# A change to a kernel

A Trainium2 kernel in raw Bass. Each change is traced through the code before it is run; then its result is given, and at the end why.

## The inputs

From the reference program:

~~~python
D_MODEL = 1024
BATCH = 1
SEQ = 256
DEPTH = 4
N_MIXERS = 3
EPS = 1e-6
N_NORMS = 6
D_FF = 2816
CONV_W = 3
ATT_HEADS = 16
ATT_HD = 64
DILATION_PAIRS = ((128, 1), (512, 4), (2048, 16))
N_GROUPS = len(DILATION_PAIRS)
ATT_BLOCK = 128
ROPE_THETA = 500000.0
ROT_DIM = ATT_HD // 4
ML_HEADS = 4
ML_DQK = 128
ML_DV = D_MODEL // ML_HEADS
ML_CHUNK = 64
ML_PROJ = 2 * ML_HEADS * ML_DQK + 2 * ML_HEADS * ML_DV + 2 * ML_HEADS
N_CONV_LAYERS = (DEPTH + 2) // 3
N_ATTN_LAYERS = (DEPTH + 1) // 3
N_MLSTM_LAYERS = DEPTH // 3
kernel_name = "hybrid_conv_dilattn_mlstm_macaron"
_drawn_inputs = setup_inputs
def setup_inputs(seed: int = 0) -> dict:
    key = jax.random.key(seed)
    ks = jax.random.split(key, 18)
    D = D_MODEL
    def w(k, shape, fan_in):
        return jax.random.normal(k, shape, jnp.float32) * fan_in ** -0.5
    return {
        "x": jax.random.normal(ks[0], (BATCH, SEQ, D), jnp.float32),
        "norm_g": 1.0 + 0.05 * jax.random.normal(ks[1], (DEPTH, N_NORMS, D), jnp.float32),
        "ffn1_wg": w(ks[2], (DEPTH, D, D_FF), D),
        "ffn1_wu": w(ks[3], (DEPTH, D, D_FF), D),
        "ffn1_wd": w(ks[4], (DEPTH, D_FF, D), D_FF),
        "ffn2_wg": w(ks[5], (DEPTH, D, D_FF), D),
        "ffn2_wu": w(ks[6], (DEPTH, D, D_FF), D),
        "ffn2_wd": w(ks[7], (DEPTH, D_FF, D), D_FF),
        "conv_w_in": w(ks[8], (N_CONV_LAYERS, D, 3 * D), D),
        "conv_k": w(ks[9], (N_CONV_LAYERS, CONV_W, D), CONV_W),
        "conv_w_out": w(ks[10], (N_CONV_LAYERS, D, D), D),
        "attn_w_in": w(ks[11], (N_ATTN_LAYERS, D, N_GROUPS * 3 * ATT_HEADS * ATT_HD), D),
        "attn_w_out": w(ks[12], (N_ATTN_LAYERS, ATT_HEADS * ATT_HD, D), ATT_HEADS * ATT_HD),
        "mlstm_w_in": w(ks[13], (N_MLSTM_LAYERS, D, ML_PROJ), D),
        "mlstm_b_i": 0.01 * jax.random.normal(ks[14], (N_MLSTM_LAYERS, ML_HEADS), jnp.float32),
        "mlstm_b_f": jnp.linspace(3.0, 6.0, ML_HEADS, dtype=jnp.float32)[None, :]
                     + 0.01 * jax.random.normal(ks[15], (N_MLSTM_LAYERS, ML_HEADS), jnp.float32),
        "mlstm_w_out": w(ks[16], (N_MLSTM_LAYERS, ML_HEADS * ML_DV, D), ML_HEADS * ML_DV),
    }
def setup_inputs(seed=0):
    import zlib
    import numpy as np
    out = dict(_drawn_inputs(seed))
    spreads = {}
    factors = {'mlstm_b_i': 56.402}
    for name, (base, spread) in spreads.items():
        noise = np.random.default_rng([zlib.crc32(name.encode()), seed]).standard_normal(out[name].shape)
        drawn = base * np.exp(spread * noise) if base else spread * noise
        out[name] = __import__('jax').numpy.asarray(drawn.astype(out[name].dtype))
    for name, factor in factors.items():
        out[name] = (out[name] * factor).astype(out[name].dtype)
    return out
~~~

## The kernel

This version passes the check below. Parts that the changes do not touch are left out, as marked.

~~~python
from contextlib import ExitStack
import concourse.bass as bass
from concourse import mybir
F32 = mybir.dt.float32
F32R = mybir.dt.float32r
ALU = mybir.AluOpType
ACT = mybir.ActivationFunctionType
P = 128
D = 1024
SEQ = 256
TILES = SEQ // P
DEPTH = 4
D_FF = 2816
EPS = 1e-6
KD = D // P
CHUNK = 256
CHUNKS = D_FF // CHUNK
FT = CHUNK // P
# ... lines 19 to 21 left out
PIECE = 2048
RAW = 3
RING = 6
CONV_W = 3
CONV_STEPS = D // 256
# ... lines 27 to 36 left out
DQK = 128
DV = D // NH
# ... lines 39 to 43 left out
T_PROBS = (slice(0, 2 * P), slice(2 * P, 5 * P))
# ... lines 45 to 47 left out
FFN_PIECES = 3 * CHUNKS
# ... lines 49 to 52 left out
LAYER_KINDS = ("conv", "att", "ml", "conv")
KINDS = [k for mixer in LAYER_KINDS for k in ("ffn", mixer, "ffn")]
COUNT = {"ffn": FFN_PIECES, "conv": CONV_PIECES, "att": ATT_PIECES, "ml": ML_PIECES}
BASE = [sum(COUNT[k] for k in KINDS[:n]) for n in range(len(KINDS) + 1)]
PIECES = BASE[-1]
SUBLAYERS = len(KINDS)
QK = 2 * NG
ML_ORDER = (8, 9, 10, 0, 1, 2, 3, 4, 5, 6, 7, 11)
Y_SCALE = {"ffn": 0.5, "conv": 1.0, "att": 1.0, "ml": 1.0}
GU_BANK = 0
T_BANK = 2
Y_BANK = 4
S_BANK = ((2, 3), (6, 7))
# ... lines 66 to 71 stand in the diff
    return {4: 4, 5: 6}.get(i, i + i // 2 - 1) if i < BLOCKS - 2 else 3 * CHUNKS - 5 + i - (BLOCKS - 2)
def down_piece(c):
    return {0: 5, CHUNKS - 3: 3 * CHUNKS - 3, CHUNKS - 2: 3 * CHUNKS - 2, CHUNKS - 1: 3 * CHUNKS - 1}.get(c, 3 * c + 4)
def build(nc, x_in, gains, first_gain, stream, gate_w, gate_b, conv_k, ident_in, rope_in, att_mask_in, ml_mask_in,
          tri_in, out):
    with ExitStack() as ctx:
        def sb(name, shape, dt=F32):
            return ctx.enter_context(nc.sbuf_tensor(name, shape, dt))
        def sem(name):
            return ctx.enter_context(nc.semaphore(name))
        ps = ctx.enter_context(nc.psum_tensor("ps", [P, 8, 512], F32))
        raw = sb("raw", [P, RAW, PIECE])
        w_high = sb("w_high", [P, RING, PIECE], F32R)
        w_low = sb("w_low", [P, RING, PIECE], F32R)
        oT_hi = sb("oT_hi", [P, KD, SEQ], F32R)
        oT_lo = sb("oT_lo", [P, KD, SEQ], F32R)
        x = sb("x", [P, TILES, D])
        xn = sb("xn", [P, TILES, D])
        gain = sb("gain", [P, 2, D])
        mean_y = sb("mean_y", [P, TILES, 2])
        mean_x = sb("mean_x", [P, TILES])
        mean_eps = sb("mean_eps", [P, 2 * TILES])
        rstd_y = sb("rstd_y", [P, TILES])
# ... lines 95 to 98 left out
        def xT_view(which):
            at = X_SHIFT[KINDS[sub_now[0]]] + which * KD * SEQ
# ... lines 101 to 103 left out
        def xT_tile(which, b, t):
            some = xT_view(which)[:, 4 * b:4 * b + 4, t * P:(t + 1) * P]
            return some.rearrange("p k (r j) -> p k r j", r=CLASSES) if KINDS[sub_now[0]] == "att" else some
        def x_in_psum(bank):
            if KINDS[sub_now[0]] == "att":
# ... lines 109 to 113 left out
        gain_T = gain[:, 0, 0:KD]
# ... lines 115 to 140 left out
        mean_first = sb("mean_first", [P, TILES])
# ... lines 142 to 153 left out
        y_ready = sem("y_ready")
        y_mean = sem("y_mean")
        y_rstd = sem("y_rstd")
        y_gained = sem("y_gained")
        x_updated = sem("x_updated")
        x_mean = sem("x_mean")
        x_rstd = sem("x_rstd")
        y_eps = sem("y_eps")
        y_sum = sem("y_sum")
# ... lines 163 to 217 left out
        decay_ready = sem("decay_ready")
        ml_copied = sem("ml_copied")
        ml_scores = sem("ml_scores")
        a_ready = sem("a_ready")
        den_step = sem("den_step")
        aT_in_psum = sem("aT_in_psum")
        aT_done = sem("aT_done")
        num_ready = sem("num_ready")
# ... lines 226 to 231 stand in the diff
        cu = from_region([2, SEQ + 2])
        z = from_region([2, SEQ])
        c_tok, cu_tok, b_tok = (from_region([TILES, 256]) for _ in range(3))
        used[0] = 0
        qk = [xn[:, 0, n * 512:(n + 1) * 512].rearrange("p (t c) -> p t c", t=TILES) for n in range(2)]
        qk.append(from_region([2, SEQ]))
        partner = [from_region([2, SEQ]) for _ in range(2)]
        qT = from_region([NG, 2, SEQ])
        kT = from_region([NG, 2, SEQ])
        v_first = (from_region([TILES, QH * HD]), xn[:, 1, 0:TILES * QH * HD].rearrange("p (t c) -> p t c", t=TILES))
# ... lines 242 to 262 left out
        diag = xn[:, :, 3 * TILES * P:4 * TILES * P]
# ... lines 264 to 278 left out
        def ffn_no(sub):
            return KINDS[:sub].count("ffn")
        def conv_no(sub):
            return KINDS[:sub].count("conv")
# ... lines 283 to 290 left out
        def h_slot(i):
            return i % 4 if i < BLOCKS - 2 else 4 + i - (BLOCKS - 2)
# ... lines 293 to 298 left out
        def y_before(joint):
            return sum(3 if kind == "ffn" else 2 for kind in KINDS[:joint - 1])
        def xT_bank(joint, t, b):
            if t and joint < SUBLAYERS and KINDS[joint] == "ffn":
                return Y_BANK + b
            return T_BANK + b
# ... lines 305 to 326 left out
        def masked_row(n, t):
            base = xn[:, n // 2, :]
# ... lines 329 to 332 left out
        def _(sp):
            sp.dma_start(x[:, 0, :], x_in[0:P, :]).then_inc(x_landed[0], 16)
            sp.dma_start(x[:, 1, :], x_in[P:2 * P, :]).then_inc(x_landed[1], 16)
            sp.dma_start(raw[:, 0, 0:PIECE // 2], stream[0][:, 0:PIECE // 2]).then_inc(first_landed, 16)
            sp.dma_start(raw[:, 0, PIECE // 2:PIECE], stream[0][:, PIECE // 2:PIECE]).then_inc(raw_landed[0], 16)
            for n in range(1, RAW):
                sp.dma_start(raw[:, n, :], stream[n]).then_inc(raw_landed[n], 16)
            for p in range(RAW, 2 * RAW):
                sp.wait_ge(piece_split, p - RAW + 1)
                sp.dma_start(raw[:, p % RAW, :], stream[p]).then_inc(raw_landed[p % RAW], 16)
            sp.dma_start(conv_kT[:, :, :, :], conv_k).then_inc(loaded, 16)
            sp.dma_start(rope[:, :, :, :], rope_in).then_inc(loaded, 16)
            sp.dma_start(att_mask[:, :], att_mask_in).then_inc(loaded, 16)
            sp.dma_start(ml_mask[:, :], ml_mask_in).then_inc(loaded, 16)
            sp.dma_start(tri[:, :], tri_in).then_inc(loaded, 16)
            sp.dma_start(gw_raw[:, :, :], gate_w).then_inc(loaded, 16)
            sp.dma_start(gate_bias[:, :], gate_b.partition_broadcast(P)).then_inc(loaded, 16)
            with sp.Fori(2, PIECES // RAW) as turn:
                for n in range(RAW):
                    sp.wait_ge(piece_split, RAW * turn + n - RAW + 1)
                    sp.dma_start(raw[:, n, :], stream[RAW * turn + n]).then_inc(raw_landed[n], 16)
            for p in range(PIECES // RAW * RAW, PIECES):
                sp.wait_ge(piece_split, p - RAW + 1)
# ... lines 356 to 364 stand in the diff
            for n in range(WARM_UP):
                nc.tensor.matmul(ps[:, GU_BANK + 1, 0:P], ones[:, :], ones[:, :], start=True, stop=True)
            def products(acc, lh, ll, rh, rl, start, stop):
                nc.tensor.matmul(acc, lh, rh, start=start, stop=False)
                nc.tensor.matmul(acc, lh, rl, start=False, stop=False)
                return nc.tensor.matmul(acc, ll, rh, start=False, stop=stop)
            def arriving(acc, joint, t, half, p, width, first_col):
                tok, slot = slice(t * P, (t + 1) * P), p % RING
                rows = [(k, slice(first_col + (k - 4 * half) * width, first_col + (k - 4 * half + 1) * width))
# ... lines 374 to 376 left out
                for k, cols in rows:
                    nc.tensor.matmul(acc, xT_high()[:, k, tok], w_high[:, slot, cols], start=k == 0, stop=False)
                x_ready(joint, t, half)
                for k, cols in rows:
                    nc.tensor.matmul(acc, xT_low()[:, k, tok], w_high[:, slot, cols], start=False, stop=False)
                weights_ready(p)
                for k, cols in rows:
                    last = nc.tensor.matmul(acc, xT_high()[:, k, tok], w_low[:, slot, cols], start=False, stop=k == KD - 1)
# ... lines 385 to 387 left out
            def transpose_x(joint, t):
# ... lines 389 to 391 left out
                for b in range(2):
                    if t == 1 and joint:
                        pe.wait_ge(xT_split, 4 * joint + b + 1)
                    for k in range(4):
                        f = (4 * b + k) * P
                        last = nc.tensor.transpose(ps[:, xT_bank(joint, t, b), k * P:(k + 1) * P], xn[:, t, f:f + P], ident[:, :])
                    last.then_inc(xT_in_psum, 1)
            def transpose_next(sub):
                if sub + 1 < SUBLAYERS:
# ... lines 401 to 403 left out
            def ffn(sub):
# ... lines 405 to 408 left out
                def early_block(i, first_x=False, meanwhile=None):
                    c, t = early(sub, i)
                    bank_free(i)
                    for half in range(2):
                        p = w0 + early_piece(c) + half
                        slot = p % RING
# ... lines 415 to 418 left out
                        for k in () if first_x else range(4 * half, 4 * half + 4):
                            tok = slice(t * P, (t + 1) * P)
                            cols = slice((k - 4 * half) * 512, (k - 4 * half + 1) * 512)
                            last = products(ps[:, GU_BANK + i % 2, :], xT_high()[:, k, tok], xT_low()[:, k, tok],
                                            w_high[:, slot, cols], w_low[:, slot, cols], k == 0, k == KD - 1)
# ... lines 424 to 429 left out
                def block(i, p, turn=0, before=0):
                    bank_free(i + before)
                    weights_ready(p + RING * turn)
                    for e in range(2):
                        for k in range(KD):
                            cols = slice(k * 256 + e * P, k * 256 + (e + 1) * P)
                            last = products(ps[:, GU_BANK + i % 2, e * SEQ:(e + 1) * SEQ], w_high[:, p % RING, cols],
                                            w_low[:, p % RING, cols], xT_high()[:, k, :], xT_low()[:, k, :],
                                            k == 0, k == KD - 1)
                    last.then_inc(piece_used, 1)
                def first_blocks():
                    x0, slot = slice(0, P), 0
                    rows = [(k, slice(k * 512, (k + 1) * 512)) for k in range(4)]
# ... lines 443 to 445 left out
                    for k, cols in rows[0:2]:
                        nc.tensor.matmul(ps[:, GU_BANK, :], xT_high()[:, k, x0], w_high[:, slot, cols], start=k == 0, stop=False)
                    x_ready(0, 0, 0)
                    for k, cols in rows[0:2]:
                        nc.tensor.matmul(ps[:, GU_BANK, :], xT_low()[:, k, x0], w_high[:, slot, cols], start=False, stop=False)
                    pe.wait_ge(piece_high, 1)
                    for k, cols in rows[2:4]:
                        nc.tensor.matmul(ps[:, GU_BANK, :], xT_high()[:, k, x0], w_high[:, slot, cols], start=False, stop=False)
                        nc.tensor.matmul(ps[:, GU_BANK, :], xT_low()[:, k, x0], w_high[:, slot, cols], start=False, stop=False)
                    pe.wait_ge(first_split, 1)
                    for k, cols in rows:
                        if k == 2:
                            weights_ready(0)
                        nc.tensor.matmul(ps[:, GU_BANK, :], xT_high()[:, k, x0], w_low[:, slot, cols], start=False, stop=False)
                    arriving(ps[:, GU_BANK + 1, :], 0, 1, 0, 0, 512, 0).then_inc(piece_used, 1)
                    arriving(ps[:, GU_BANK, :], 0, 0, 1, 1, 512, 0).then_inc(gu_ready, 1)
                    arriving(ps[:, GU_BANK + 1, :], 0, 1, 1, 1, 512, 0).then_inc(piece_used, 1)
                def transpose_h(i):
                    c, t = early(sub, i)
                    pe.wait_ge(h_ready, h0 + i + 1)
                    for j in range(FT):
                        last = nc.tensor.transpose(ps[:, T_BANK + c, j * SEQ + t * P:j * SEQ + (t + 1) * P],
# ... lines 468 to 485 stand in the diff
                                            c == 0 and j == 0, False)
                    if t == 1:
                        last.then_inc(piece_used, 1)
                def down_both(c, turn=0):
                    if c < EARLY // 2:
                        pe.wait_ge(hT_split, s0 + c + 1)
                    else:
                        pe.wait_ge(hT_split, s0 + splits_up_to(FT * c + 1) + 4 * turn)
                    for t in range(TILES):
                        down(c, w0 + down_piece(c), t, turn)
# ... lines 496 to 510 left out
                transpose_h(2)
                block(4, w0 + block_piece(4))
                transpose_h(3)
                down_both(0)
                block(5, w0 + block_piece(5))
                down_both(1)
                with pe.Fori(0, (CHUNKS - 5) // 2) as turn:
                    unit(2, turn)
# ... lines 519 to 526 stand in the diff
                                pe.wait_ge(hT_split, s0 + splits_up_to(FT * c + 1))
                                weights_ready(p)
                            if t == 1 and half == 1 and c == CHUNKS - 1:
                                transpose_next(sub)
                            for j in range(FT):
                                cols = slice(j * D + half * 512, j * D + half * 512 + 512)
                                tok, at = slice(t * P, (t + 1) * P), h_slot(FT * c + j)
                                last = products(ps[:, Y_BANK + 2 * t + half, :], oT_hi[:, at, tok], oT_lo[:, at, tok],
                                                w_high[:, p % RING, cols], w_low[:, p % RING, cols], False,
                                                c == CHUNKS - 1 and j == FT - 1)
                            if t == 1 and half == 1:
                                last.then_inc(piece_used, 1)
                            elif c == CHUNKS - 1:
                                last.then_inc(y_ready, 1)
            def project_out(sub):
                p0 = w_of(sub + 1) - OUT_PIECES
                for t in range(TILES):
                    tok = slice(t * P, (t + 1) * P)
                    for q in range(OUT_PIECES):
                        slot = (p0 + q) % RING
                        weights_ready(p0 + q)
                        if t == 0 and q % 2 == 0:
                            pe.wait_ge(oT_split, ot_before(sub) + OT[KINDS[sub]] * (q // 2 + 1) // 2)
                        for k4 in range(4):
                            if t == 1 and q == OUT_PIECES - 1 and k4 == 2:
                                transpose_next(sub)
                            k, cols = 4 * (q // 2) + k4, slice(k4 * 512, (k4 + 1) * 512)
                            last = products(ps[:, Y_BANK + 2 * t + q % 2, :], oT_hi[:, k, tok], oT_lo[:, k, tok],
                                            w_high[:, slot, cols], w_low[:, slot, cols], k == 0, k == KD - 1)
                        if t == 1:
                            last.then_inc(piece_used, 1)
                        elif q >= OUT_PIECES - 2:
                            last.then_inc(y_ready, 1)
            def features_half(slot, acc, j):
                for k in range(KD):
                    cols = slice(k * 256 + j * P, k * 256 + (j + 1) * P)
                    last = products(acc, w_high[:, slot, cols], w_low[:, slot, cols], xT_high()[:, k, :],
                                    xT_low()[:, k, :], k == 0, k == KD - 1)
                return last
            def features_first(slot, bank):
                for j in range(2):
                    last = features_half(slot, ps[:, bank, j * SEQ:(j + 1) * SEQ], j)
                return last
            def tokens_first(slot, acc, t, meanwhile=None):
                for k in range(KD):
                    tok, cols = slice(t * P, (t + 1) * P), slice(k * 256, (k + 1) * 256)
                    last = products(acc, xT_high()[:, k, tok], xT_low()[:, k, tok], w_high[:, slot, cols],
                                    w_low[:, slot, cols], k == 0, k == KD - 1)
# ... lines 575 to 577 left out
            def first_three(sub, t, tile0_done, first=0, last=2):
                for i in range(first, last + 1):
                    p, acc = w_of(sub) + i, ps[:, FIRST_BANKS[t][i], 0:256]
# ... lines 581 to 588 left out
            def conv(sub):
# ... lines 590 to 592 left out
                for s in range(1, CONV_STEPS):
                    for part in range(3):
# ... lines 595 to 598 left out
                        features_first(p % RING, FIRST_BANKS[s % 2][part]).then_inc(piece_used, 1)
# ... lines 600 to 610 left out
            def attention(sub):
                w0 = w_of(sub)
                def unit(quarter, n):
# ... lines 614 to 617 left out
                    acc = ps[:, att_bank(quarter, n), 0:256]
# ... lines 619 to 739 left out
                for q in (2, 3):
                    project_out_of(0, q, (7,)).then_inc(y_ready, 1)
# ... lines 742 to 746 left out
            def mlstm(sub):
# ... lines 748 to 756 left out
                def feature_piece(i, bank):
                    weights_ready(w0 + i)
                    pe.wait_ge(ml_copied, i - 2)
                    features_first((w0 + i) % RING, bank).then_inc(piece_used, 1)
# ... lines 761 to 851 left out
        def _(act):
            act.dma_start(ident[:, :], ident_in).then_inc(ident_landed, 16)
            act.dma_start(gain_T, first_gain).then_inc(gain_landed, 16)
            def high(p, turn=0):
# ... lines 856 to 858 left out
                if p >= RING:
                    act.wait_ge(piece_used, p - RING + 1 + RING * turn)
                nc.scalar.activation(w_high[:, p % RING, :], raw[:, p % RAW, :], ACT.Copy).then_inc(piece_high, 1)
            def square_y(joint, t, half):
                if t == 0:
                    act.wait_ge(y_ready, y_before(joint) + half + 1)
                elif half == 0 and after_ffn(joint):
                    act.wait_ge(y_ready, y_before(joint) + 3)
                else:
                    act.wait_ge(piece_used, BASE[joint] - 1 + half)
                nc.scalar.activation(xn[:, t, half * 512:(half + 1) * 512], ps[:, Y_BANK + 2 * t + half, :], ACT.Square,
                                     scale=1.0 / (32 * Y_SCALE[KINDS[joint - 1]]),
                                     accum_out=mean_y[:, t, half:half + 1]).then_inc(y_mean, 1)
            def square_x(joint, t):
                if joint:
                    act.wait_ge(x_updated, TILES * (joint - 1) + t + 1)
                else:
                    act.wait_ge(x_landed[t], 16)
                nc.scalar.activation(xn[:, t, :], x[:, t, :], ACT.Square, scale=1.0 / 32,
                                     accum_out=mean_x[:, t:t + 1]).then_inc(x_mean, 1)
            def first_xT(t, b):
# ... lines 880 to 882 left out
                for k in range(4):
                    last = nc.scalar.activation(xT_tile(0, b, t)[:, k, :], x_in_psum(xT_bank(0, t, b))[:, k, :], ACT.Copy,
                                                scale=gain_T[:, 4 * b + k:4 * b + k + 1])
                last.then_inc(xT_high_done, 1)
            def xT(joint, t, halves=(0, 1)):
                for b in halves:
                    act.wait_ge(xT_in_psum, 4 * joint + 2 * t + b + 1)
                    nc.scalar.activation(xT_tile(0, b, t), x_in_psum(xT_bank(joint, t, b)),
                                         ACT.Copy).then_inc(xT_high_done, 1)
            def silu_of(sub, i, turn=0):
                if i < EARLY and early(sub, i)[1] == 0:
                    act.wait_ge(gu_ready, 2 * ffn_no(sub) + early(sub, i)[0] + 1)
                else:
                    p = early_piece(early(sub, i)[0]) + 1 if i < EARLY else block_piece(i)
                    act.wait_ge(piece_used, w_of(sub) + p + 1 + RING * turn)
                nc.scalar.activation(silu[:, i % 2, :], ps[:, GU_BANK + i % 2, 0:SEQ], ACT.Silu).then_inc(silu_done, 1)
            def early_h_high(sub, c):
                act.wait_ge(hT_in_psum, 2 * ffn_no(sub) + c + 1)
                nc.scalar.activation(oT_hi[:, FT * c:FT * (c + 1), :].rearrange("p a b -> p (a b)"), ps[:, T_BANK + c, :],
                                     ACT.Copy).then_inc(hT_high_done, 1)
            def h_high(sub, i, turn=0):
                act.wait_ge(h_ready, BLOCKS * ffn_no(sub) + i + 1 + 4 * turn)
                if i == EARLY:
                    act.wait_ge(piece_used, w_of(sub) + down_piece(0) + 1)
                nc.scalar.activation(oT_hi[:, h_slot(i), :], h[:, i % 2, :], ACT.Copy).then_inc(hT_high_done, 1)
            def att_copy_out(sub, quarter, n):
# ... lines 909 to 914 left out
                if i > QK:
                    row = (2 * (i - QK - 1) + t) * CW
                    for r in range(CLASSES):
                        last = nc.scalar.activation(v_rest[row:row + CW, r, :], at[r * CW:(r + 1) * CW, :], ACT.Copy)
                    last.then_inc(proj_copied, 1)
                    return
                if i == 0:
                    nc.scalar.activation(v_first[quarter % 2][:, t, :], at, ACT.Copy).then_inc(proj_copied, 1)
# ... lines 923 to 926 left out
                nc.scalar.activation(qk[no % 3][:, t, :], at, ACT.Copy).then_inc(proj_copied, 1)
            def load_gains(joint):
                act.dma_start(gain[:, 0, :], gains[2 * joint + 1].partition_broadcast(P)).then_inc(gain_landed, 16)
                if joint + 1 < SUBLAYERS:
                    act.dma_start(gain[:, 1, :], gains[2 * joint + 2].partition_broadcast(P)).then_inc(gain_landed, 16)
            def joint_part(joint):
                w0 = w_of(joint)
                if joint:
                    square_y(joint, 0, 0)
                    square_y(joint, 0, 1)
                    if not after_ffn(joint):
# ... lines 938 to 946 stand in the diff
                    square_x(joint, 1)
                    first_xT(0, 0)
                    first_xT(0, 1)
                    act.wait_ge(raw_landed[0], 16)
                    nc.scalar.activation(w_high[:, 0, PIECE // 2:PIECE], raw[:, 0, PIECE // 2:PIECE], ACT.Copy)\
                        .then_inc(piece_high, 1)
                    first_xT(1, 0)
                    first_xT(1, 1)
# ... lines 955 to 958 left out
                if joint:
                    square_y(joint, 1, 0)
                    xT(joint, 0)
                    square_y(joint, 1, 1)
# ... lines 963 to 970 left out
                xT(joint, 1)
                if KINDS[joint] not in ("att", "ml"):
# ... lines 973 to 1014 left out
            def conv(sub):
                w0, n0 = w_of(sub), CONV_STEPS * conv_no(sub)
                def copy_token_rows(t, part, to):
                    if t == 0:
                        act.wait_ge(conv_tile0, 3 * conv_no(sub) + part + 1)
                    else:
                        act.wait_ge(piece_used, w0 + part + 1)
                    nc.scalar.activation(to[:, t, :], ps[:, FIRST_BANKS[t][part], 0:256], ACT.Copy).then_inc(token_copied, 1)
                def o_high(s):
                    act.wait_ge(conv_ready, n0 + s + 1)
                    nc.scalar.activation(oT_hi[:, 2 * s:2 * s + 2, :], z, ACT.Copy).then_inc(oT_high_done, 1)
# ... lines 1026 to 1032 left out
                for s in range(1, CONV_STEPS):
# ... lines 1034 to 1037 left out
                    nc.scalar.activation(c_sb.rearrange("p a b -> p (a b)"), ps[:, FIRST_BANKS[s % 2][0], :],
                                         ACT.Copy).then_inc(c_copied, 1)
# ... lines 1040 to 1045 left out
            def attention(sub):
                w0 = w_of(sub)
                def exp(quarter, pair, t):
                    act.wait_ge(max_ready, 4 * quarter + 2 * pair + 2 - t)
                    for e in range(2):
                        some = probs[:, 2 * pair + e, T_PROBS[t]]
                        last = nc.scalar.activation(some, some, ACT.Exp, scale=HD ** -0.5, bias=nmax[:, pair, t, e:e + 1],
                                                    accum_out=den[:, pair, t, e:e + 1])
                    last.then_inc(exp_done, 1)
                def copy_pT(quarter, pair, b, bank):
                    act.wait_ge(pT_in_psum, PT_PARTS * (2 * quarter + pair) + b + 1)
                    some = (slice(2 * P, 4 * P), slice(0, 2 * P), slice(4 * P, 5 * P))[b]
                    to = probs[:, 2 * pair:2 * pair + 2, some]
                    at = ps[:, bank, 0:len(PT_BLOCKS[b]) * P].rearrange("p (e c) -> p e c", e=2)
                    nc.scalar.activation(to, at, ACT.Copy).then_inc(pT_done, 1)
# ... lines 1061 to 1104 left out
            def mlstm(sub):
                w0 = w_of(sub)
                act.wait_ge(loaded, CONSTS)
                nc.scalar.activation(gw_high[:, :, :], gw_raw[:, :, :], ACT.Copy).then_inc(gw_high_done, 1)
# ... lines 1109 to 1116 left out
                for t in range(TILES):
                    for i in range(3):
                        gate_out(i, t)
                        if t == 1 and i == 2:
                            act.wait_ge(gates_in_psum, 1)
                            nc.scalar.activation(gT[0:2 * NH, :], ps[0:2 * NH, 2, 0:SEQ], ACT.Copy).then_inc(gT_copied, 1)
# ... lines 1123 to 1128 left out
                def copy_out(i):
# ... lines 1130 to 1135 left out
                    nc.scalar.activation(to.rearrange("p a b -> p (a b)"), ps[:, bank, :], ACT.Copy,
                                         scale=DQK ** -0.5 if 5 <= i < 7 else 1.0).then_inc(ml_copied, 1)
# ... lines 1138 to 1147 left out
                def copy_aT(n):
# ... lines 1149 to 1151 left out
                    nc.scalar.activation(aT[:, n % 2, :], ps[:, 4 + n % 2, 0:3 * P], ACT.Copy).then_inc(aT_done, 1)
                def o_high(n):
                    act.wait_ge(mhT_in_psum, n + 1)
                    nc.scalar.activation(oT_hi[:, 2 * n:2 * n + 2, :].rearrange("p a b -> p (a b)"), ps[:, 2 + n % 2, :],
                                         ACT.Copy).then_inc(oT_high_done, 1)
# ... lines 1157 to 1176 left out
            for sub, kind in enumerate(KINDS):
# ... lines 1178 to 1184 left out
            joint_part(SUBLAYERS)
        @block.vector
        def _(dve):
            nc.vector.memset(minus_half[:, :], -0.5).then_inc(consts_set, 1)
            nc.vector.memset(ones[:, :], 1.0).then_inc(consts_set, 1)
            def low(p, turn=0):
                if p >= PIECES:
                    return
                dve.wait_ge(piece_high, p + 1 + RING * turn)
                nc.vector.tensor_tensor(w_low[:, p % RING, :], raw[:, p % RAW, :], w_high[:, p % RING, :],
                                        ALU.subtract).then_inc(piece_split, 1)
            def gain_y(joint, t, half):
                n, cols = TILES * (joint - 1) + t, slice(half * 512, (half + 1) * 512)
                dve.wait_ge(y_mean, 2 * n + half + 1)
                if half == 0:
                    nc.vector.tensor_scalar(mean_first[:, t:t + 1], mean_y[:, t, 0:1], EPS / Y_SCALE[KINDS[joint - 1]] ** 2, None,
                                            ALU.add).then_inc(y_eps, 1)
                else:
                    dve.wait_ge(y_eps, n + 1)
                    nc.vector.tensor_tensor(mean_eps[:, t:t + 1], mean_y[:, t, 1:2], mean_first[:, t:t + 1],
                                            ALU.add).then_inc(y_sum, 1)
# ... lines 1206 to 1219 stand in the diff
                dve.wait_ge(x_rstd, TILES * joint + t + 1)
                if joint == 0:
                    nc.vector.tensor_scalar(xn[:, t, :], x[:, t, :], rstd_x[:, t:t + 1], None, ALU.mult).then_inc(xn_ready, 1)
                    return
                nc.vector.scalar_tensor_tensor(out=xn[:, t, :], in0=x[:, t, :], scalar=rstd_x[:, t:t + 1],
                                               in1=gain[:, 1, :], op0=ALU.mult, op1=ALU.mult).then_inc(xn_ready, 1)
            def first_xT(t, b):
                dve.wait_ge(xT_high_done, 2 * t + b + 1)
                for k in range(4):
                    last = nc.vector.scalar_tensor_tensor(out=xT_tile(1, b, t)[:, k, :], in0=x_in_psum(xT_bank(0, t, b))[:, k, :],
                                                          scalar=gain_T[:, 4 * b + k:4 * b + k + 1], in1=xT_tile(0, b, t)[:, k, :],
                                                          op0=ALU.mult, op1=ALU.subtract)
                last.then_inc(xT_split, 1)
            def xT(joint, t, halves=(0, 1)):
                for b in halves:
                    dve.wait_ge(xT_high_done, 4 * joint + 2 * t + b + 1)
                    nc.vector.tensor_tensor(xT_tile(1, b, t), x_in_psum(xT_bank(joint, t, b)), xT_tile(0, b, t),
                                            ALU.subtract).then_inc(xT_split, 1)
            def times_up(sub, i, turn=0):
# ... lines 1239 to 1241 left out
                nc.vector.tensor_tensor(h[:, i % 2, :], silu[:, i % 2, :], ps[:, GU_BANK + i % 2, SEQ:2 * SEQ],
                                        ALU.mult).then_inc(h_ready, 1)
            def early_h_low(sub, c):
                dve.wait_ge(hT_high_done, H_SPLITS * ffn_no(sub) + c + 1)
                at = slice(FT * c, FT * (c + 1))
                nc.vector.tensor_tensor(oT_lo[:, at, :].rearrange("p a b -> p (a b)"), ps[:, T_BANK + c, :],
                                        oT_hi[:, at, :].rearrange("p a b -> p (a b)"), ALU.subtract).then_inc(hT_split, 1)
            def h_low(sub, i, turn=0):
                dve.wait_ge(hT_high_done, H_SPLITS * ffn_no(sub) + splits_up_to(i) + 4 * turn)
                nc.vector.tensor_tensor(oT_lo[:, h_slot(i), :], h[:, i % 2, :], oT_hi[:, h_slot(i), :],
                                        ALU.subtract).then_inc(hT_split, 1)
            def rotate(quarter, i):
# ... lines 1254 to 1263 left out
                nc.vector.tensor_tensor(to, q, rope[:, 0, :, :], ALU.mult)
                dve.wait_ge(partner_found, no + 1)
                nc.vector.tensor_tensor(other, other, rope[:, 1, :, :], ALU.mult).then_inc(rope_products, 1)
                dve.wait_ge(rope_products, no + 1)
                nc.vector.tensor_tensor(to, to, other, ALU.add).then_inc(rope_done, 1)
            def joint_part(joint):
                w0 = w_of(joint)
                if joint:
                    gain_y(joint, 0, 0)
                    gain_y(joint, 0, 1)
                    update_x(joint, 0)
                    if not after_ffn(joint) and not after_att(joint):
                        low(w0 + 2)
                if joint < SUBLAYERS:
# ... lines 1278 to 1291 stand in the diff
                    nc.vector.tensor_copy(w_high[:, 0, 0:PIECE // 2], raw[:, 0, 0:PIECE // 2]).then_inc(first_high, 1)
                    first_xT(0, 0)
                    dve.wait_ge(first_high, 1)
                    nc.vector.tensor_tensor(w_low[:, 0, 0:PIECE // 2], raw[:, 0, 0:PIECE // 2], w_high[:, 0, 0:PIECE // 2],
                                            ALU.subtract).then_inc(first_split, 1)
                    dve.wait_ge(piece_high, 1)
                    nc.vector.tensor_tensor(w_low[:, 0, PIECE // 2:PIECE], raw[:, 0, PIECE // 2:PIECE],
                                            w_high[:, 0, PIECE // 2:PIECE], ALU.subtract).then_inc(piece_split, 1)
# ... lines 1300 to 1309 left out
                else:
                    pre_norm(joint, 1)
                    if KINDS[joint] != "att":
# ... lines 1313 to 1315 left out
                xT(joint, 1)
                if KINDS[joint] == "att":
# ... lines 1318 to 1357 left out
            def conv(sub):
# ... lines 1359 to 1363 left out
                for t in range(TILES):
# ... lines 1365 to 1369 left out
                    nc.vector.tensor_tensor(cu_tok[:, t, :], c_tok[:, t, :], ps[:, FIRST_BANKS[t][1], 0:256],
                                            ALU.mult).then_inc(token_cu_ready, 1)
                    low(w0 + 5 + t)
                low(w0 + 7)
                for s in range(CONV_STEPS):
# ... lines 1375 to 1380 left out
                    else:
# ... lines 1382 to 1384 left out
                        nc.vector.tensor_tensor(cu[:, :, 2:SEQ + 2], c_sb,
                                                ps[:, banks[1], :].rearrange("p (j c) -> p j c", j=2),
                                                ALU.mult).then_inc(cu_ready, 1)
# ... lines 1388 to 1404 left out
                    nc.vector.tensor_tensor(z, z, b, ALU.mult).then_inc(conv_ready, 1)
# ... lines 1406 to 1411 left out
            def attention(sub):
                w0, o0 = w_of(sub), ot_before(sub)
                dve.wait_ge(loaded, CONSTS)
                def mask(quarter, pair, t):
# ... lines 1416 to 1426 left out
                    nc.vector.tensor_scalar(nmax[:, pair, t, :], smax[:, pair, t, :], -HD ** -0.5, None,
                                            ALU.mult).then_inc(max_ready, 1)
                def normalize(quarter, pair, t):
# ... lines 1430 to 1433 left out
                    for e in range(2):
                        some = probs[:, 2 * pair + e, T_PROBS[t]]
                        last = nc.vector.tensor_scalar(some, some, rden[:, pair, t, e:e + 1], None, ALU.mult)
                    last.then_inc(probs_ready, 1)
                def o_low(quarter, pair, bank):
                    k = 2 * quarter + pair
                    dve.wait_ge(oT_high_done, o0 + k + 1)
                    nc.vector.tensor_tensor(token_order(oT_lo[:, k, :]),
                                            class_order(ps[:, bank, 0:SEQ]),
                                            token_order(oT_hi[:, k, :]), ALU.subtract).then_inc(oT_split, 1)
# ... lines 1444 to 1487 left out
            def mlstm(sub):
# ... lines 1489 to 1501 left out
                nc.vector.tensor_scalar(neg_f, forget, -1.0, None, ALU.mult).then_inc(gate_step, 1)
# ... lines 1503 to 1531 left out
                nc.vector.tensor_scalar(neg_m, rmax, 0.0, -1.0, ALU.max, ALU.mult).then_inc(ml_max_ready, 1)
# ... lines 1533 to 1535 left out
                def a_of(n):
# ... lines 1537 to 1546 left out
                    nc.vector.tensor_scalar(neg_den[:, n, :], mden[:, n, :], -1.0, None, ALU.mult).then_inc(den_step, 1)
# ... lines 1548 to 1555 left out
                def gated_h(n):
# ... lines 1557 to 1561 left out
                    for t in range(TILES):
                        nc.vector.scalar_tensor_tensor(out=mh[:, n % 2, t, :], in0=ps[:, 6 + n % 2, t * DV:(t + 1) * DV],
                                                       scalar=mrden[:, n, t:t + 1], in1=mog[:, n, t, :], op0=ALU.mult,
                                                       op1=ALU.mult).then_inc(mh_scaled, 1)
                def o_low(n):
                    dve.wait_ge(oT_high_done, o0 + n + 1)
                    nc.vector.tensor_tensor(oT_lo[:, 2 * n:2 * n + 2, :].rearrange("p a b -> p (a b)"),
                                            ps[:, 2 + n % 2, :], oT_hi[:, 2 * n:2 * n + 2, :].rearrange("p a b -> p (a b)"),
# ... lines 1570 to 1584 left out
            for sub, kind in enumerate(KINDS):
# ... lines 1586 to 1591 left out
                    low(w_of(sub + 1) + 1)
            joint_part(SUBLAYERS)
        @block.gpsimd
        def _(pool):
            pool.wait_ge(consts_set, 1)
            for joint in range(SUBLAYERS + 1):
                for t in range(TILES):
                    if joint:
# ... lines 1600 to 1605 stand in the diff
                        nc.gpsimd.tensor_tensor(rstd_x[:, t:t + 1], mean_eps[:, n:n + 1], minus_half[:, :], ALU.pow)\
                            .then_inc(x_rstd, 1)
def lay_out(inputs):
    import numpy as np
    w = {k: np.asarray(v) for k, v in inputs.items()}
    stream = np.empty((PIECES, P, PIECE), np.float32)
    def columns(m, c, n):
        return m[:, c:c + n].reshape(KD, P, n).transpose(1, 0, 2)
# ... lines 1614 to 1617 left out
    for sub, kind in enumerate(KINDS):
        p, n = BASE[sub], done[kind]
        done[kind] += 1
        if kind == "ffn":
# ... lines 1622 to 1630 left out
            for c in range(CHUNKS):
                stream[p + down_piece(c)] = wd[c * CHUNK:(c + 1) * CHUNK].reshape(FT, P, D).transpose(1, 0, 2).reshape(P, PIECE)
        elif kind == "conv":
            for s in range(CONV_STEPS):
                for part, third in enumerate((1, 2, 0)):
                    stream[p + 3 * s + part] = columns(w["conv_w_in"][n], third * D + 256 * s, 256).reshape(P, PIECE)
            put_out(p + 3 * CONV_STEPS, w["conv_w_out"][n])
        elif kind == "att":
            for quarter in range(QUARTERS):
                thirds = [2] + [3 * g + e for g in range(NG) for e in range(2)] + [3 * g + 2 for g in (1, 2)]
                for i, part in enumerate(ATT_ORDER[quarter]):
                    third = thirds[part]
                    stream[p + QP * quarter + i] = columns(w["attn_w_in"][n], third * D + 256 * quarter, 256).reshape(P, PIECE)
# ... lines 1644 to 1657 left out
    half = ROT // 2
# ... lines 1659 to 1666 left out
        at = T_PROBS[t].start
# ... lines 1668 to 1696 left out
~~~

## The check

Each version is built for the chip and then run in the instruction-level simulator with its race detector on. The run must end, and the outputs must be finite and agree with the reference within bounds. A version can fail by a data race, a semaphore race, a deadlock, NaN or inf, wrong values, a read of memory that it has not written, or a refusal by the build. The simulator fills memory that was never written with NaN and refuses most reads of bytes that still belong to an earlier tile.

## Change 1, to the kernel above

~~~diff
--- before.py
+++ after.py
@@ -66,6 +66,7 @@
 PT_BLOCKS = (((0, 2), (0, 3), (1, 2), (1, 3)), ((0, 0), (0, 1), (1, 0), (1, 1)), ((0, 4), (1, 4)))
 PT_PARTS = len(PT_BLOCKS)
 FIRST_BANKS = ((4, 5, 0), (1, 6, 7))
+LAST = 384
 def early_piece(c):
     return 2 * c
 def block_piece(i):
@@ -226,6 +227,8 @@
         mh_scaled = sem("mh_scaled")
         mhT_in_psum = sem("mhT_in_psum")
         stored = sem("stored")
+        last_scaled = sem("last_scaled")
+        last_part = sem("last_part")
         CONSTS = 16 * 7
         used[0] = 0
         c_sb = from_region([2, SEQ])
@@ -356,9 +359,11 @@
                 sp.dma_start(raw[:, p % RAW, :], stream[p]).then_inc(raw_landed[p % RAW], 16)
             for t in range(TILES):
                 sp.wait_ge(x_updated, TILES * (SUBLAYERS - 1) + t + 1)
-                cols = slice(0, 512 if t else D)
+                cols = slice(0, LAST if t else D)
                 sp.dma_start(out[t * P:(t + 1) * P, cols], x[:, t, cols]).then_inc(stored, 16)
-            sp.wait_ge(stored, 16 * (TILES + 1))
+            sp.wait_ge(last_part, 1)
+            sp.dma_start(out[P:2 * P, 2 * LAST:D], x[:, 1, 2 * LAST:D]).then_inc(stored, 16)
+            sp.wait_ge(stored, 16 * (TILES + 2))
         @block.tensor
         def _(pe):
             pe.wait_ge(consts_set, 2)
@@ -468,18 +473,21 @@
                                                    h[:, i % 2, j * P:(j + 1) * P], ident[:, :])
                     if t == 1:
                         last.then_inc(hT_in_psum, 1)
+                def last_acc(part):
+                    return ps[:, T_BANK, 0:256] if part else ps[:, Y_BANK + 3, 0:256]
                 def down(c, p, t, turn=0):
                     weights_ready(p + RING * turn)
                     for half in range(2):
                         for j in range(FT):
                             cols = slice(j * D + half * 512, j * D + half * 512 + 512)
                             tok, at = slice(t * P, (t + 1) * P), h_slot(FT * c + j)
-                            if t == 1 and half == 1 and j == FT - 1:
+                            if t == 1 and half == 1 and (j == FT - 1 or sub == SUBLAYERS - 1):
                                 for part in range(2):
                                     some = slice(cols.start + part * 256, cols.start + part * 256 + 256)
-                                    last = products(ps[:, Y_BANK + 2 * t + half, part * 256:part * 256 + 256],
-                                                    oT_hi[:, at, tok], oT_lo[:, at, tok], w_high[:, p % RING, some],
-                                                    w_low[:, p % RING, some], False, False)
+                                    acc = last_acc(part) if sub == SUBLAYERS - 1 else \
+                                        ps[:, Y_BANK + 2 * t + half, part * 256:part * 256 + 256]
+                                    last = products(acc, oT_hi[:, at, tok], oT_lo[:, at, tok], w_high[:, p % RING, some],
+                                                    w_low[:, p % RING, some], c == 0 and j == 0, False)
                                 continue
                             last = products(ps[:, Y_BANK + 2 * t + half, :], oT_hi[:, at, tok], oT_lo[:, at, tok],
                                             w_high[:, p % RING, cols], w_low[:, p % RING, cols],
@@ -519,8 +527,22 @@
                     unit(3, turn)
                 for i in range(BLOCKS - 4, BLOCKS):
                     block(i, w0 + block_piece(i))
+                def last_columns():
+                    for part in range(2):
+                        for c in range(CHUNKS - 3, CHUNKS):
+                            slot = (w0 + down_piece(c)) % RING
+                            for j in range(FT):
+                                first = j * D + 512 + part * 256
+                                at = h_slot(FT * c + j)
+                                last = products(last_acc(part), oT_hi[:, at, P:2 * P], oT_lo[:, at, P:2 * P],
+                                                w_high[:, slot, first:first + 256], w_low[:, slot, first:first + 256], False,
+                                                c == CHUNKS - 1 and j == FT - 1)
+                        last.then_inc(y_ready, 1)
                 for t in range(TILES):
                     for half in range(2):
+                        if sub == SUBLAYERS - 1 and t == 1 and half == 1:
+                            last_columns()
+                            continue
                         for c in range(CHUNKS - 3, CHUNKS):
                             p = w0 + down_piece(c)
                             if t == 0 and half == 0:
@@ -938,9 +960,18 @@
                         high(w0 + 2)
                 if joint == SUBLAYERS:
                     square_y(joint, 1, 0)
-                    square_y(joint, 1, 1)
+                    for part in range(2):
+                        cols = slice(512 + part * 256, 768 + part * 256)
+                        act.wait_ge(y_ready, y_before(joint) + 4 + part)
+                        nc.scalar.activation(xn[:, 1, cols], ps[:, T_BANK if part else Y_BANK + 3, 0:256], ACT.Square,
+                                             scale=1.0 / (32 * Y_SCALE[KINDS[joint - 1]]),
+                                             accum_out=mean_y[:, 1, 1:2] if part else mean_x[:, 1:2]).then_inc(y_mean, 1)
+                    act.wait_ge(y_gained, 2 * TILES * SUBLAYERS + 1)
+                    act.wait_ge(y_rstd, TILES * SUBLAYERS)
+                    nc.scalar.activation(xn[:, 1, 2 * LAST:D], xn[:, 1, 2 * LAST:D], ACT.Copy,
+                                         scale=rstd_y[:, 1:2]).then_inc(last_scaled, 1)
                     act.wait_ge(x_updated, TILES * SUBLAYERS + 1)
-                    act.dma_start(out[P:2 * P, 512:D], x[:, 1, 512:D]).then_inc(stored, 16)
+                    act.dma_start(out[P:2 * P, LAST:2 * LAST], x[:, 1, LAST:2 * LAST]).then_inc(stored, 16)
                     return
                 square_x(joint, 0)
                 if joint == 0:
@@ -1206,14 +1237,32 @@
                 dve.wait_ge(gain_landed, 16 * min(1 + 2 * joint, 2 * SUBLAYERS))
                 nc.vector.tensor_tensor(xn[:, t, cols], ps[:, Y_BANK + 2 * t + half, :], gain[:, 0, cols],
                                         ALU.mult).then_inc(y_gained, 1)
+            def gain_last():
+                n = TILES * SUBLAYERS - 1
+                for part in range(2):
+                    cols = slice(512 + part * 256, 768 + part * 256)
+                    dve.wait_ge(y_mean, 2 * n + part + 2)
+                    if part == 0:
+                        dve.wait_ge(y_eps, n + 1)
+                        nc.vector.tensor_tensor(mean_x[:, 0:1], mean_x[:, 1:2], mean_first[:, 1:2], ALU.add).then_inc(y_eps, 1)
+                    else:
+                        dve.wait_ge(y_eps, n + 2)
+                        nc.vector.tensor_tensor(mean_eps[:, 1:2], mean_y[:, 1, 1:2], mean_x[:, 0:1], ALU.add).then_inc(y_sum, 1)
+                    nc.vector.tensor_tensor(xn[:, 1, cols], ps[:, T_BANK if part else Y_BANK + 3, 0:256], gain[:, 0, cols],
+                                            ALU.mult).then_inc(y_gained, 1)
+            def update_last():
+                dve.wait_ge(y_gained, 2 * TILES * SUBLAYERS + 1)
+                dve.wait_ge(y_rstd, TILES * SUBLAYERS)
+                for part in range(2):
+                    cols = slice(part * LAST, (part + 1) * LAST)
+                    nc.vector.scalar_tensor_tensor(out=x[:, 1, cols], in0=xn[:, 1, cols], scalar=rstd_y[:, 1:2],
+                                                   in1=x[:, 1, cols], op0=ALU.mult, op1=ALU.add).then_inc(x_updated, 1)
             def update_x(joint, t):
                 n = TILES * (joint - 1) + t
                 dve.wait_ge(y_gained, 2 * n + 2)
                 dve.wait_ge(y_rstd, n + 1)
-                for half in range(2 if joint == SUBLAYERS and t else 1):
-                    cols = slice(512 * half, 512 * (half + 1)) if joint == SUBLAYERS and t else slice(0, D)
-                    nc.vector.scalar_tensor_tensor(out=x[:, t, cols], in0=xn[:, t, cols], scalar=rstd_y[:, t:t + 1],
-                                                   in1=x[:, t, cols], op0=ALU.mult, op1=ALU.add).then_inc(x_updated, 1)
+                nc.vector.scalar_tensor_tensor(out=x[:, t, :], in0=xn[:, t, :], scalar=rstd_y[:, t:t + 1],
+                                               in1=x[:, t, :], op0=ALU.mult, op1=ALU.add).then_inc(x_updated, 1)
             def pre_norm(joint, t):
                 dve.wait_ge(x_mean, TILES * joint + t + 1)
                 nc.vector.tensor_scalar(mean_eps[:, TILES + t:TILES + t + 1], mean_x[:, t:t + 1], EPS, None, ALU.add).then_inc(x_sum, 1)
@@ -1278,14 +1327,15 @@
                     pre_norm(joint, 0)
                 if joint:
                     gain_y(joint, 1, 0)
-                    if joint < SUBLAYERS:
-                        xT(joint, 0)
+                    if joint == SUBLAYERS:
+                        gain_last()
+                        update_last()
+                        return
+                    xT(joint, 0)
                     if after_att(joint):
                         low(w0 + 2)
                     gain_y(joint, 1, 1)
                     update_x(joint, 1)
-                if joint == SUBLAYERS:
-                    return
                 if joint == 0:
                     pre_norm(joint, 1)
                     dve.wait_ge(first_landed, 16)
@@ -1600,6 +1650,9 @@
                         pool.wait_ge(y_sum, TILES * (joint - 1) + t + 1)
                         nc.gpsimd.tensor_tensor(rstd_y[:, t:t + 1], mean_eps[:, t:t + 1], minus_half[:, :], ALU.pow)\
                             .then_inc(y_rstd, 1)
+                    if joint == SUBLAYERS and t == 1:
+                        pool.wait_ge(last_scaled, 1)
+                        nc.gpsimd.tensor_tensor(x[:, 1, 2 * LAST:D], xn[:, 1, 2 * LAST:D], x[:, 1, 2 * LAST:D], ALU.add)                            .then_inc(last_part, 1)
                     if joint < SUBLAYERS:
                         n = TILES + t
                         pool.wait_ge(x_sum, TILES * joint + t + 1)
~~~

### Trace

1. The hunks, in order.
   - `LAST = 384` is a Python constant.
   - New semaphores `last_scaled` and `last_part`.
   - SP tail: tile 1 columns 0:384 are stored, then 768:1024 after `last_part`; the `stored` total becomes 16*(TILES+2).
   - PE `down`: in sub 11, tile 1 half 1 goes as two 256-column accumulators, bank 7 (`Y_BANK + 3`) and bank 2 (`T_BANK`).
   - PE tail: `last_columns` replaces the (t=1, half=1) loop and raises `y_ready` twice.
   - ACT joint 12: two 256-wide squares, an in-place scale of `xn[:, 1, 768:1024]`, and a store of columns 384:768.
   - DVE: `gain_last` and `update_last` are added, and `update_x` is simplified.
   - DVE `joint_part`: joint 12 returns early.
   - Pool: one add into `x[:, 1, 768:1024]`.

2. Output coverage. Tile 0 stores 0:1024. Tile 1 stores 0:384 (SP), 384:768 (ACT) and 768:1024 (SP), with no gap or overlap. That is 4 DMAs, so `stored` reaches 64, and SP waits for 16*(2+2)=64. The full total is awaited, which is the only kind of wait the Trainium skill's DMA page accepts as proof of landing.

3. PE start flags. `c == 0 and j == 0` is now passed in the split branch. For sub < 11 the branch is entered only with j = FT-1 = 1, so the flag is False as before. For sub 11, c=0, j=0, part 0 starts bank 7 and part 1 starts bank 2. At j=1 both are False. Units 2 and 3 in the Fori have c ≠ 0, so False. `last_columns` passes False and stops at c=10, j=1. Could one start clear the other's written bits? The zero region is one 2 KiB bank (Trainium skill, PSUM), and the two groups lie in different banks, so each keeps its bits.

4. Bank 2 before its first accumulation. `transpose_h` writes `T_BANK + c`, so chunk 0's transposed h lies in bank 2. ACT reads it in `early_h_high(sub, 0)` and DVE in `early_h_low(sub, 0)`. Does the new start=True overtake those reads? `down_both(0)` waits `hT_split >= s0 + 0 + 1`. That increment is on DVE's read of bank 2, which itself waited `hT_high_done`, which is on ACT's read. `hT_in_psum`, awaited by ACT, rises after the t==1 transpose of that chunk. Closed by `pe.wait_ge(hT_split, s0 + c + 1)`.

5. Bank 2 afterwards. `transpose_h(3)` is issued before `down_both(0)`. Blocks 4 to 21 use `GU_BANK + i % 2`, banks 0 and 1. Later h is copied from `h[:, i % 2, :]` in SBUF by `h_high` and `h_low`, without PSUM. `transpose_next(11)` does nothing, as 12 is not below SUBLAYERS. If early order puts chunk 1 in bank 3, its late reads touch only bank 3. No printed access enters bank 2 until the final square.

6. Operands of `last_columns`. Chunks 8, 9, 10 give i = 16..21, with `h_slot` 0,1,2,3,4,5, all distinct. Their pieces are 30, 31, 32 past w0, in three distinct ring slots. The hT and weight waits stand in the t=0, half=0 pass, earlier on PE. Columns `j*D + 512 + part*256` run to 1024+512+256+256 = 2048, exactly PIECE. These match `some` in `down`: cols.start + part*256.

7. The dropped `piece_used` increments: three are lost at the end of sub 11. Who waited for them? `square_y(12, 1, 1)`, now removed, did; `square_y(12,1,0)` waits `y_ready` because the previous kind is ffn. `high` reuses a slot only for a later piece, and 32 is the last piece of the kernel. No remaining printed wait needs them.

8. `y_ready`. Sub 11 raises it at t0h0, t0h1 and t1h0 (+1, +2, +3), then part 0 (+4) and part 1 (+5). ACT waits `y_before(12) + 4 + part`. These agree. ACT then reads bank 7 while PE writes bank 2, so there is no shared bank.

9. `y_mean`. With n = 23, `gain_y(12,1,0)` waits 47, and `gain_last` waits 2*23+0+2 = 48 and 49. ACT raises 47 by the half-0 square and 48, 49 by the parts. Thus DVE reads bank 7 after ACT finished with it, and bank 2 likewise; ACT squaring bank 2 beside DVE on bank 7 is harmless.

10. Mean. `mean_first[:, 1:2]` is the first square mean plus scaled EPS, with `y_eps` = 24. Part 0 waits 24, writes `mean_x[:, 0:1]` = part-0 sum + first, raising 25. Part 1 waits n+2 = 25, adds `mean_y[:, 1, 1:2]`, and raises `y_sum` to 24. The three pieces cover 512+256+256 columns with the same scale 1/(32*0.5). Pool waits `y_sum` 2*11+1+1 = 24. Same-engine reads are each behind a semaphore, as the Trainium skill's VectorE page demands.

11. Reuse of `mean_x`. Is `pre_norm(11, 1)` possibly still reading column 1 when ACT overwrites it? That read raises `x_sum`, Pool raises `x_rstd`, DVE raises `xn_ready`, and PE's transposes and products follow before `y_ready`. ACT's wait for `y_ready` closes it. Column 0 was written by ACT's `square_x(11,0)`, already seen by DVE through `x_mean`. Accumulating into column 1 touches other bytes than DVE's write to column 0.

12. `y_gained`. `gain_y(12,1,0)` raises it to 47, `gain_last` to 48 and 49. `update_last` and ACT both wait 2*2*12+1 = 49, and both wait `y_rstd` 24. The 49 covers every column of `xn[:, 1, :]`, including 384:512 from half 0. `gain[:, 0, :]` was awaited by `gain_y` earlier on DVE.

13. Three engines on tile 1. ACT scales `xn[:, 1, 768:1024]` in place. DVE reads `xn` and updates `x` in 0:384 and 384:768. Pool waits `last_scaled`, then writes `x[:, 1, 768:1024]`. The ranges are disjoint. Older reads of that x range, DVE's pre-norm and ACT's `square_x`, precede `y_gained` 49 and the ACT instruction respectively, both ahead of `last_scaled`. The result is x + xn*rstd, the same formula as DVE's. Pool's operands are all SBUF, legal for it, and the add is fp32. ACT Copy with a [P,1] scale is used in `first_xT` too, and its pointer `rstd_y` is Pool's, awaited. The spaces before `.then_inc` stay on one line, valid Python.

14. `x_updated`. Joint 12: tile 0 gives 23, then 24 and 25 by parts. SP waits 23 and 24; ACT waits 2*12+1 = 25. For joints below 12 `update_x` still raises one per tile.

15. Cycle check. PE needs nothing from the tail. ACT squares → DVE `y_sum` → Pool `y_rstd` → ACT scale → Pool add → SP. DVE needs only the squares and `y_rstd`. Pool runs its pow before waiting `last_scaled`. No cycle. In `joint_part`, joints 1..11 keep xT, low, gain, update; joint 0 skips the block; joint 12 previously returned at the same logical place.

16. Semaphores grow by two. The full list is partly left out; no printed count nears the 256 on the core, of which some are reserved. No new SBUF is taken.

17. Weighing: every wait matches an increment, and no fault was found. The riskiest new access is the accumulation in bank 2, and it is closed by the `hT_split` wait in `down_both`. The forecast is a clean run.

Verdict before the run: it passes the check (chance of passing: 93 in 100).

### Result

The version passed the check. It also gave the right result on a Trainium2 chip.

## Why change 1 passed

A near version failed with a data race:

~~~text
RaceCondition: Single-core race (core 0)
READ(x) without proper synchronization with prior op WRITE(x) which is DVE instruction #1319, but this READ is only synchronized with DVE instructions through #1318. The current op is SDMA packets on HWDGE queue of Activation (qActDynamicHW) engines 0,1,2,3,4,5,6,7,8,9,10,11,12,13,14,15 (#25 on engine 0).
[cut]
~~~

From that version to this one:

~~~diff
--- before.py
+++ after.py
@@ -362,4 +362,6 @@
                 cols = slice(0, LAST if t else D)
                 sp.dma_start(out[t * P:(t + 1) * P, cols], x[:, t, cols]).then_inc(stored, 16)
+            sp.wait_ge(last_part, 1)
+            sp.dma_start(out[P:2 * P, 2 * LAST:D], x[:, 1, 2 * LAST:D]).then_inc(stored, 16)
             sp.wait_ge(stored, 16 * (TILES + 2))
         @block.tensor
@@ -969,5 +971,5 @@
                     nc.scalar.activation(xn[:, 1, 2 * LAST:D], xn[:, 1, 2 * LAST:D], ACT.Copy,
                                          scale=rstd_y[:, 1:2]).then_inc(last_scaled, 1)
-                    act.wait_ge(x_updated, TILES * SUBLAYERS)
+                    act.wait_ge(x_updated, TILES * SUBLAYERS + 1)
                     act.dma_start(out[P:2 * P, LAST:2 * LAST], x[:, 1, LAST:2 * LAST]).then_inc(stored, 16)
                     return
@@ -1652,6 +1654,4 @@
                         pool.wait_ge(last_scaled, 1)
                         nc.gpsimd.tensor_tensor(x[:, 1, 2 * LAST:D], xn[:, 1, 2 * LAST:D], x[:, 1, 2 * LAST:D], ALU.add)                            .then_inc(last_part, 1)
-                        pool.wait_ge(last_part, 1)
-                        nc.gpsimd.dma_start(out[P:2 * P, 2 * LAST:D], x[:, 1, 2 * LAST:D]).then_inc(stored, 16)
                     if joint < SUBLAYERS:
                         n = TILES + t
~~~

The easiest place to break is the store of tile 1's middle columns. `update_last` splits tile 1's update into columns 0:384 and 384:768, and each raises `x_updated` by 1. Joints 1 to 11 bring the count to 22 and joint 12's tile 0 to 23, so the two parts bring it to 24 and 25. SP stores 0:384 after 24. ACT stores 384:768, which only the second part writes, and `act.wait_ge(x_updated, TILES * SUBLAYERS + 1)` asks for 25.

The near version waited for `TILES * SUBLAYERS`, which is 24. That is met by the first part, so the store could read columns still being written. The message fits: a read of `x` on `qActDynamicHW`, synchronized with DVE only through #1318, against the write by DVE #1319. Those are likely the first and second parts; the message gives no source lines.

The deciding rule comes from the message: the read must be synchronized with the DVE write itself. The counts come from the code. ACT's own queue gives no help, because DVE is the writer.

The last 256 columns are covered separately: the Pool add raises `last_part`, and SP waits for it before storing 768:1024.

The trace in hindsight. The forecast was right. Step 14 decided it: "24 and 25 by parts" against "ACT waits 2*12+1 = 25", which is exactly the wait that the near version had one too low. The closing step instead ranked bank 2 as the riskiest access, closed by the `hT_split` wait. Step 5 rested partly on left-out lines, the early order and the body of `unit`, and said "No printed access". Step 16 left the full semaphore list open; the pass shows that the build accepted it. The chip run gave the right result too, which is evidence for that run and not an ordering proof.

To carry over. When one counted update is split into parts stored by different queues, recount the semaphore after each part and check that each store waits for the count raised by the part that writes its own columns.
